# A change to a kernel

A Trainium2 kernel in raw Bass. Each change is traced through the code before it is run; then its result is given, and at the end why.

## The inputs

From the reference program:

~~~python
D_MODEL = 1024
BATCH = 1
SEQ = 256
DEPTH = 2
N_META = 16
BLOCK = 128
N_A_LAYERS = DEPTH // 2
N_B_LAYERS = DEPTH - N_A_LAYERS
CONV_WIDTH = 31
N_HEADS = 8
HEAD_DIM = D_MODEL // (2 * N_HEADS)
V_DIM = 2 * HEAD_DIM
ROT_DIM = HEAD_DIM // 4
ROPE_THETA = 500000.0
PEER_HEADS = 8
PEER_KEYS = 128
PEER_EXPERTS = PEER_KEYS * PEER_KEYS
PEER_HALF = 128
PEER_QDIM = 2 * PEER_HALF
PEER_TOPK = 16
PEER_CHUNK = 128
EPS = 1e-6
N_MIXERS = 3
HEAD_DIM_2 = 64
N_HEADS_2 = D_MODEL // HEAD_DIM_2
D_FF = 4 * D_MODEL
ROPE_THETA_2 = 10000.0
NORM_EPS = 1e-6
NEG_INF = -1e30
NSA_KV_GROUPS = 4
NSA_CMP_LEN = 32
NSA_CMP_STRIDE = 16
NSA_CMP_HIDDEN = 4 * HEAD_DIM_2
NSA_SEL_LEN = 64
NSA_TOP_N = 16
NSA_WINDOW = 512
NSA_SEL_QBLOCK = 32
NSA_FORCE_BONUS = 1000.0
FOX_QBLOCK = 128
SWA_KV_HEADS = 2
SWA_WINDOW = 128
BAND_QBLOCK = 128
N_LAYERS_A = len(range(0, DEPTH, N_MIXERS))
N_LAYERS_B = len(range(1, DEPTH, N_MIXERS))
N_LAYERS_C = len(range(2, DEPTH, N_MIXERS))
def setup_inputs(seed=0):
    out = dict(first_inputs(seed))
    for name, value in second_inputs(seed + 1).items():
        if name != "x":
            out[name + "_2"] = value
    return out
def setup_inputs(seed=0):
    import zlib
    import numpy as np
    out = dict(_drawn_inputs(seed))
    spreads = {}
    factors = {'a_norm_g': 8.0,
     'a_pw1_b': 3.706,
     'a_ln_g': 5.103,
     'a_ln_b': 3.687,
     'kv_norm_g': 6.938,
     'b_norm_g': 8.0,
     'b_lambda_k2': 3.258,
     'b_subln_g': 7.771,
     'f_norm_g': 8.0,
     'f_wq': 3.143,
     'f_subkey1': 3.248,
     'f_subkey2': 3.227,
     'f_u': 3.524,
     'f_v': 3.118,
     'final_norm_g': 5.728}
    for name, (base, spread) in spreads.items():
        noise = np.random.default_rng([zlib.crc32(name.encode()), seed]).standard_normal(out[name].shape)
        drawn = base * np.exp(spread * noise) if base else spread * noise
        out[name] = jnp.asarray(drawn.astype(out[name].dtype))
    for name, factor in factors.items():
        out[name] = (out[name] * factor).astype(out[name].dtype)
    return out
~~~

## The kernel

This version passes the check below. Parts that the changes do not touch are left out, as marked.

~~~python
from contextlib import ExitStack
import numpy as np
import concourse.bass as bass
from concourse import mybir
F32 = mybir.dt.float32
F32R = mybir.dt.float32r
U32 = mybir.dt.uint32
I32 = mybir.dt.int32
ALU = mybir.AluOpType
ACT = mybir.ActivationFunctionType
AX_X = mybir.AxisListType.X
P = 128
D = 1024
NC = D // P
META = 16
SEQ = 256
T0 = META + SEQ
NT = SEQ // P
CONV_W = 31
EPS = 1e-6
HEADS = 8
TOPK = 16
KEYS = 128
LAM_INIT = float(0.8 - 0.6 * np.exp(-0.3 * 1))
NEG = -1e30
# ... lines 26 to 31 left out
NCMP = (SEQ - CMP_L) // CMP_STEP + 1
GROUPS = 4
SCALE = 0.125
# ... lines 35 to 38 left out
NCAND = sum(na * nb for _, na, nb in CAND_ROWS)
# ... lines 40 to 56 left out
STAGES = [
# ... lines 58 to 65 left out
    ("dense", dict(chunks=2 * KEYS - EARLY[0], what="peer", tokens=SEQ, n=KEYS, early=EARLY[0], layer=0, meta=True,
                   finals=NC, joined=True)),
# ... lines 68 to 77 stand in the diff
    ("peer_select", dict(layer=1, tokens=SEQ)),
    ("dense", dict(chunks=2 * KEYS - EARLY[1], what="peer", tokens=SEQ, n=KEYS, early=EARLY[1], layer=1, finals=NC,
                   joined=True)),
# ... lines 81 to 94 left out
    ("norm", dict(gain="norm_g_2", gi=6, tokens=SEQ, squares=NC, of="halves", joined=True)),
    ("dense", dict(chunks=2 * FFC, what="mlp", tokens=SEQ, n=FFC, early=0, layer=0, gi=7, squares=NC, joined=True)),
    ("norm_add", dict(finals=NC // 2, joined=True)),
# ... lines 98 to 109 stand in the diff
        bars += not q.get("joined")
        squares_n += q.get("squares", 0)
# ... lines 112 to 118 left out
        rope_chunks += {"kv_proj": 8, "q_proj": 8, "nsa_proj": 14}.get(kind, 0)
        if kind == "dense":
# ... lines 121 to 129 stand in the diff
            picks += NT
        out.append(s)
# ... lines 132 to 135 left out
def build_program(nc, dram, spill, meta_dram, out):
    stages = lay_out_stages()
    with ExitStack() as ctx:
        def sb(name, shape, dt=F32):
            return ctx.enter_context(nc.sbuf_tensor(name, shape, dt))
        def sem(name):
            return ctx.enter_context(nc.semaphore(name))
        h = sb("h", [P, NC, T0])
        x_hi = sb("x_hi", [P, NC, T0], F32R)
        x_lo = sb("x_lo", [P, NC, T0], F32R)
# ... lines 146 to 159 left out
        small = sb("small", [P, 96])
# ... lines 161 to 166 left out
        arena = sb("arena", [P, ARENA])
        banks = ctx.enter_context(nc.psum_tensor("banks", [P, 8, 512], F32))
        cols = {}
        at = 0
# ... lines 171 to 173 left out
        ident, mean_w, iota = cols["ident"], cols["mean_w"], cols["iota"]
# ... lines 175 to 208 left out
        pv.at = max(pv.at, pq.at)
# ... lines 210 to 213 left out
        first = dict(tk, hit=hit0, code=pv(HEADS, NCAND), posf=pv(HEADS, TOPK), ex=pv(HEADS, TOPK))
# ... lines 215 to 217 left out
        pv.at = P * KEYS
        second = dict(tk, hit=pv(HEADS * TOPK, NCAND), code=pv(HEADS, NCAND), posf=pv(HEADS, TOPK), ex=pv(HEADS, TOPK))
# ... lines 220 to 235 left out
        av = Carve()
# ... lines 237 to 244 stand in the diff
        o_sq = av(NT, D)
        mo = o_sq.rearrange("p t n -> p (t n)").rearrange("p (c t) -> p c t", c=NC)
# ... lines 247 to 255 stand in the diff
            set_b[name] = arena[:, at:at + n]
# ... lines 257 to 261 left out
        at = cc_at
# ... lines 263 to 272 left out
        cc.at = (cc.at + 7) // 8 * 8
# ... lines 274 to 282 left out
        cc.at = max(cc.at, fz_end)
        rope_out = Carve(cc.at)(3, SEQ)
        pair_p = cc(3, 2 * SEQ)
        cc.at = (cc.at + 7) // 8 * 8
# ... lines 287 to 290 left out
        cc.at = max(cc.at, blocks_at + 2 * 2 * 2 * SEQ)
# ... lines 292 to 299 left out
        v_at = 4 * NC * SEQ
        fox_v_hi, fox_v_lo = rounded("fox_v_hi", v_at, 2, 8, 2, P), rounded("fox_v_lo", cmp_at, 2, 8, 2, P)
        nsa_v_hi, nsa_v_lo = rounded("nsa_v_hi", v_at, 2, 2, 2, 2, P), rounded("nsa_v_lo", v_at + 16 * P, 2, 2, 2, 2, P)
        mask_r = rounded("mask_r", v_at + 32 * P, 2 * SEQ)
        ident_r = rounded("ident_r", v_at + 32 * P + 2 * SEQ, P)
        assert v_at + 32 * P + 2 * SEQ + P <= 13024
        pair_pT = rounded("pair_pT", blocks_at, 2, 2, 2 * SEQ)
        kc_hi, kc_lo = rounded("kc_hi", cmp_at, 2, 32), rounded("kc_lo", cmp_at + 64, 2, 32)
        vc_hi, vc_lo = rounded("vc_hi", cmp_at + 128, 2, 4, P), rounded("vc_lo", cmp_at + 128 + NC * P, 2, 4, P)
        cmp_pT_hi = rounded("cmp_pT_hi", cmp_at + 128 + 2 * NC * P, 2, SEQ)
        cmp_pT_lo = rounded("cmp_pT_lo", cmp_at + 128 + 2 * NC * P + 2 * SEQ, 2, SEQ)
        decay = nc.alloc_sbuf_tensor_at("decay", [16, 2, 2 * SEQ], F32R, offset=arena_from + 4 * decay_at)
        pair_row_max, pair_neg_max, pair_row_sum, pair_coef_ = (att_small[:, i] for i in range(4))
# ... lines 313 to 325 stand in the diff
        x_scaled, x_hi_ready, x_lo_ready = sem("x_scaled"), sem("x_hi_ready"), sem("x_lo_ready")
# ... lines 327 to 360 left out
        raw_ready, rot_ready, cos_ready, rope_done = (sem(n) for n in ("raw_ready", "rot_ready", "cos_ready", "rope_done"))
# ... lines 362 to 367 left out
        act_ready, gated_ready = sem("act_ready"), sem("gated_ready")
# ... lines 369 to 375 stand in the diff
        pair_scored, pair_max, pair_exp, pair_coef = (sem(n) for n in ("pair_scored", "pair_max", "pair_exp", "pair_coef"))
        pair_scaled, pair_scaled_pool, pair_turned = (sem(n) for n in ("pair_scaled", "pair_scaled_pool", "pair_turned"))
        pair_hi, pair_lo, pair_weighed, out_hi, out_lo = (sem(n) for n in (
# ... lines 379 to 422 left out
            def mark(self, ins):
                ins.then_inc(self.sem, 1)
                self.n += 1
                return self.n
            def join(self, n=None):
                self.eng.wait_ge(self.sem, self.n if n is None else n)
            def link(self, ins):
                self.mark(ins)
                self.join()
# ... lines 432 to 497 left out
        def block_rows(eng, kv):
            src = (kcT, vcT)[kv]
            dst = blocks[kv].rearrange("p l (g c) -> p l g c", g=GROUPS)
            for g in range(GROUPS):
                rows = slice(64 * (g % 2), 64 * (g % 2) + 64)
                tokens = src[rows, g // 2].rearrange("p (c l f) -> p l f c", l=8, f=2)
                for par in range(2):
                    for half in range(2):
                        ins = eng.tensor_tensor(
                            dst[64 * par:64 * par + 64, 8 * half:8 * half + 8, g],
# ... lines 508 to 539 stand in the diff
                sp.dma_start(h[:, 2 * j:2 * j + 2, :], dram["x"][:, 2 * j:2 * j + 2]).then_inc(x_landed[j], 16)
# ... lines 541 to 597 left out
                def store(k, i=None):
                    sp.wait_ge(early_act_ready, plus(e0 + k + 1, i, 4))
                    sp.dma_start(spill[bass.ds(plus(k, i, 4), 1), :, 0:s["tokens"]].rearrange("a p n -> (a p) n"),
                                 early_act[:, k % 4, 0:s["tokens"]]).then_inc(spill_stored[k % 4], 16)
# ... lines 602 to 633 left out
        def _(pe):
# ... lines 635 to 638 left out
            def project(n, bank, tokens, i=None, x_run=None, parts=None):
                tk_ = tok_slice(tokens)
                for half in range(2):
                    pe.wait_ge(lo_ready, plus(2 * n + half + 1, i, 16))
                    for c in range(4):
                        cc_ = 4 * half + c
                        if x_run is not None:
                            pe.wait_ge(x_lo_ready, NC * x_run + cc_ + 1)
                        if parts is not None:
                            pe.wait_ge(parts[0], parts[1] + cc_ + 1)
                        mm = three(banks[:, bank, 0:tokens], lambda w: w[:, half_of(n, half), c * P:(c + 1) * P],
                                   x_hi[:, cc_, tk_], x_lo[:, cc_, tk_], cc_ == 0, cc_ == NC - 1)
                    mm.then_inc(half_used, 1)
# ... lines 652 to 680 left out
            def norm_twice(s):
# ... lines 682 to 688 left out
                spread_rstd(s["su0"] + 2, SEQ, rstd2_col, SEQ).then_inc(rstd_spread, 2)
# ... lines 690 to 699 left out
            def proj(s, tokens):
# ... lines 701 to 707 stand in the diff
# ... lines 708 to 714 left out
                tiles = peer_token_tiles(s["tokens"])
# ... lines 716 to 743 left out
                def turn(i):
                    pe.wait_ge(tile_picks, s["pt0"] + (len(tiles) if i else 1))
                    if i:
                        pe.wait_ge(picks_stored, s["pk0"] + i)
                    elif len(tiles) > NT:
                        pe.wait_ge(meta_x_ready, 1)
                    for j, src in enumerate((pk["k1"], pk["k2"], pk["gate"].rearrange("p a b -> p (a b)"))):
                        mm = pe.transpose(banks[:, 4, j * P:(j + 1) * P], src, ident)
                    mm.then_inc(picks_turned, 1)
# ... lines 753 to 892 left out
            def attend_pairs(s, units):
# ... lines 894 to 925 left out
                def turn(u):
                    pe.wait_ge(pair_scaled, p0 + u + 1)
                    pe.wait_ge(pair_scaled_pool, p0 + u + 1)
                    if u >= 2:
                        pe.wait_ge(pair_lo, p0 + u - 1)
                    for n, at in enumerate((SEQ + P, 0, SEQ)):
                        mm = pe.transpose(banks[:, 2 + u % 2, n * P:(n + 1) * P], pair_p[:, u % 3, at:at + P], ident)
                    mm.then_inc(pair_turned, 1)
                def weigh(u):
                    un = units[u]
                    pe.wait_ge(pair_lo, p0 + u + 1)
                    if un["first"] and un["chunk"] >= 2:
                        pe.wait_ge(out_lo, o0 + un["chunk"] - 1)
                    o = banks[:, 4 + un["chunk"] % 2, 0:SEQ]
                    first = un["first"]
                    if not fox and un["last"]:
                        if u == 3:
                            pe.wait_ge(cmp_pT_ready, 1)
                        pair, r = un["chunk"] // 4, un["chunk"] % 4
                        for v, p in ((vc_hi, cmp_pT_hi), (vc_hi, cmp_pT_lo), (vc_lo, cmp_pT_hi)):
                            pe.matmul(o, v[:, pair, r], p[:, pair], start=False, stop=False, skip_group_check=True)
                    for kt, (vh, vl) in enumerate(un["v"]):
                        at = SEQ if kt == 0 else 0
                        ph, pl = (pair_pT[:, u % 2, i, at:at + SEQ] for i in range(2))
                        for n, (v, p) in enumerate(((vh, ph), (vh, pl), (vl, ph))):
                            mm = pe.matmul(o, v, p, start=first, stop=un["last"] and kt == 1 and n == 2, skip_group_check=True)
                            first = False
                    mm.then_inc(pair_weighed, 1)
# ... lines 954 to 957 left out
                for u in range(len(units) + 3):
# ... lines 959 to 962 left out
                    if 2 <= u < len(units) + 2:
# ... lines 964 to 1012 stand in the diff
                        pe.wait_ge(bank_free, s["bf0"] + m - 3)
                    project(s["n0"] + m, m % 4, SEQ, x_run=s["x0"] - 1 if m == 0 else None)
# ... lines 1015 to 1020 left out
            for s in stages:
# ... lines 1022 to 1033 left out
                    proj_keep(s)
# ... lines 1035 to 1047 stand in the diff
            steps = Steps(act, act_step)
            def square(dst, src, n=1):
                act.activation(dst, src, ACT.Square).then_inc(squares_ready, n)
            def load_root_table():
                act.activation(small[:, 2:3], eps, ACT.Sqrt)
# ... lines 1053 to 1058 left out
            def norm_twice_roots(s):
                act.wait_ge(sum_ready, s["su0"] + 2)
# ... lines 1061 to 1152 left out
                tiles, e0 = peer_token_tiles(s["tokens"]), s["e0"]
# ... lines 1154 to 1161 left out
                    act.wait_ge(tile_scores, s["pt0"] + i + 1)
# ... lines 1163 to 1174 left out
                def store(g):
                    act.wait_ge(spread_summed, s["gg0"] + g + 1)
                    act.activation(arena[:, 256 * g:256 * (g + 1)], banks[:, g % 4, 0:256], ACT.Copy).then_inc(spread_stored, 1)
                def exps(i):
                    act.wait_ge(tops_ready, s["pt0"] + i + 1)
                    ex = tile_tk[i]["ex"]
                    act.activation(ex, ex, ACT.Exp).then_inc(exps_ready, 1)
# ... lines 1182 to 1338 left out
            def attend_pairs(s, units):
# ... lines 1340 to 1347 left out
                def exps(u):
                    act.wait_ge(pair_max, p0 + u + 1)
                    if u >= 3:
                        act.wait_ge(pair_turned, p0 + u - 2)
                    for t, n in enumerate((P, SEQ)):
                        ins = act.activation(pair_p[:, u % 3, t * SEQ:t * SEQ + n], banks[:, u % 2, t * SEQ:t * SEQ + n], ACT.Exp,
                                             bias=pair_neg_max[:, u % 3, t:t + 1], scale=SCALE,
                                             accum_out=pair_row_sum[:, u % 3, t:t + 1])
                    ins.then_inc(pair_exp, 1)
                def round_turned(u):
# ... lines 1358 to 1360 left out
                    act.activation(pair_pT[:, u % 2, 0, P:2 * SEQ], banks[:, 2 + u % 2, 0:3 * P], ACT.Copy).then_inc(pair_hi, 1)
                def round_out(u):
                    c = units[u]["chunk"]
                    act.wait_ge(pair_weighed, p0 + u + 1)
                    act.activation(x_hi[:, c, META:T0], banks[:, 4 + c % 2, 0:SEQ], ACT.Copy).then_inc(out_hi, 1)
                for u in range(len(units) + 4):
# ... lines 1367 to 1372 left out
                    if 2 <= u < len(units) + 2:
# ... lines 1374 to 1414 stand in the diff
                    act.wait_ge(half_used, 2 * (s["n0"] + m + 1))
                    dst = q_hi[:, m] if m < 8 else k_hi[:, m - 8]
                    act.activation(dst, banks[:, m % 4, 0:SEQ], ACT.Copy).then_inc(qk_hi, 1)
# ... lines 1418 to 1420 left out
                act.activation(fz[0:16, 2], fz[0:16, 1], ACT.Ln, bias=1.0).then_inc(forget_abs, 1)
                for m in range(16, 24):
                    follow(split_hi, act, s["n0"] + m)
                    if m == 18:
                        act.wait_ge(decay_split, 1)
                        act.activation(decay[:, 0].rearrange("p (a t) -> p a t", a=2),
                                       fz[0:16, 4].unsqueeze(1).broadcast_to([16, 2, SEQ]), ACT.Copy).then_inc(decay_hi, 1)
# ... lines 1428 to 1437 left out
            for s in stages:
# ... lines 1439 to 1449 left out
                elif kind == "q_proj":
# ... lines 1451 to 1463 stand in the diff
            steps = Steps(dve, dve_step)
# ... lines 1465 to 1527 left out
            def proj_add(s):
                tk_ = tok_slice(s["tokens"])
                for m in range(8):
# ... lines 1531 to 1533 left out
                    if s["bias"]:
                        ins = dve.scalar_tensor_tensor(out=dst, in0=src, scalar=vec("a_pw2_b", 0, m), in1=dst,
# ... lines 1536 to 1556 left out
                tiles = peer_token_tiles(s["tokens"])
                def tops(i):
                    t0, n = tiles[i]
                    k, nh, tk = s["pt0"] + i, tile_heads(t0), tile_tk[i]
# ... lines 1561 to 1563 left out
                    top16(P, lambda m: tile_scores_sb[i][:, m], tk["vals"], tk["idx"], tk["rest"], 2 * nh)\
# ... lines 1565 to 1579 left out
                        dve.wait_ge(tile_scores, s["pt0"] + len(tiles))
# ... lines 1581 to 1586 left out
                    k, nh, tk = s["pt0"] + i, tile_heads(t0), tile_tk[i]
# ... lines 1588 to 1737 left out
            def kv_proj(s):
# ... lines 1739 to 1741 left out
                dve.wait_ge(x_lo_ready, NC * b["x0"])
# ... lines 1743 to 1749 left out
            def q_proj(s):
                for j in range(2):
                    steps.link(dve.tensor_tensor(lam_tmp[:, j], lam_vecs[:, 2 * j], lam_vecs[:, 2 * j + 1], ALU.mult))
                dve.reduce_sum(lam_sum, lam_tmp, AX_X).then_inc(lam_sums, 1)
                rope(s, 8, SEQ, lambda m: qT[:, m], set_b["rope_sin"][:, META:T0])
# ... lines 1755 to 1760 stand in the diff
# ... lines 1761 to 1775 left out
            def nsa_compress(s):
# ... lines 1777 to 1800 left out
            def attend_pairs(s, units):
# ... lines 1802 to 1828 left out
                def maxima(u):
                    dve.wait_ge(pair_scored, p0 + u + 1)
                    steps.link(dve.reduce_max(pair_row_max[:, u % 3], banks[:, u % 2, :].rearrange("p (t k) -> p t k", t=2), AX_X))
                    dve.tensor_scalar(pair_neg_max[:, u % 3], pair_row_max[:, u % 3], -SCALE, None, ALU.mult).then_inc(pair_max, 1)
# ... lines 1833 to 1855 left out
                for u in range(len(units) + 4):
# ... lines 1857 to 1864 left out
                    if 2 <= u < len(units) + 2:
# ... lines 1866 to 1917 stand in the diff
                    hi, lo = (q_hi[:, m], q_lo[:, m]) if m < 8 else (k_hi[:, m - 8], k_lo[:, m - 8])
                    dve.wait_ge(qk_hi, m + 1)
                    dve.tensor_tensor(lo, banks[:, m % 4, 0:SEQ], hi.bitcast(F32), ALU.subtract).then_inc(bank_free, 1)
# ... lines 1921 to 1926 left out
                dve.tensor_scalar(fz[0:16, 4], fz[0:16, 2], -1.0 / SCALE, None, ALU.mult).then_inc(decay_split, 1)
# ... lines 1928 to 1950 left out
            for s in stages:
# ... lines 1952 to 1956 left out
# ... lines 1957 to 1963 stand in the diff
                    for m in range(s["chunks"]):
# ... lines 1965 to 1968 left out
# ... lines 1969 to 1975 stand in the diff
            steps = Steps(pool, pool_step)
            def remainder(s):
                tk_ = tok_slice(s.get("tokens", T0))
                for c in range(NC):
                    pool.wait_ge(x_hi_ready, NC * s["x0"] + c + 1)
                    pool.tensor_tensor(x_lo[:, c, tk_], squares[:, c, tk_], x_hi[:, c, tk_].bitcast(F32), ALU.subtract)\
                        .then_inc(x_lo_ready, 1)
            def presum(s):
                tk_ = tok_slice(s.get("tokens", SEQ))
                for c in range(1, NC - 2):
                    pool.wait_ge(squares_ready, s["sq0"] + c + 1)
                    ins = pool.tensor_tensor(squares[:, 0, tk_], squares[:, 0, tk_], squares[:, c, tk_], ALU.add)
# ... lines 1988 to 1990 left out
            def norm_add(s):
# ... lines 1992 to 2022 left out
            def peer_topk(s):
                tiles = peer_token_tiles(s["tokens"])
                def codes(i):
# ... lines 2026 to 2032 left out
                    for a, na, nb in CAND_ROWS:
                        o = tk["code"][:, :, at:at + na * nb].rearrange("p h (a b) -> p h a b", b=nb)
                        ins = pool.tensor_tensor(o, f[:, :, 0, a:a + na].unsqueeze(3).broadcast_to([P, nh, na, nb]),
# ... lines 2036 to 2038 left out
                def hits(i):
                    k, tk = s["pt0"] + i, tile_tk[i]
# ... lines 2041 to 2043 left out
                    for hd in range(HEADS):
                        code = tk["code"][:, hd].unsqueeze(1).broadcast_to([P, TOPK, NCAND])
                        ins = pool.tensor_tensor(hit4[:, hd], hit4[:, hd], code, ALU.mult)
# ... lines 2047 to 2143 left out
def rope_constants(rotated, half, theta, n_tokens, first=0):
# ... lines 2145 to 2158 left out
    ident = np.eye(P, dtype=np.float32)
    iota = np.broadcast_to(np.arange(P, dtype=np.float32), (P, P))
    tri = np.where(q[None, :] <= q[:, None], 0.0, NEG).astype(np.float32)
# ... lines 2162 to 2172 left out
    return tuple(np.ascontiguousarray(x, dtype=np.float32) for x in (a, b, cc))
def kernel(**inputs):
# ... lines 2175 to 2184 left out
    arrays = {}
# ... lines 2186 to 2191 left out
    arrays["const_c"] = np.concatenate([
        arrays["const_c"], nsa[:, 2560:2608].reshape(NC, P, 48).transpose(1, 0, 2).reshape(P, -1),
        fox[:, 3072:3088].reshape(NC, P, 16).transpose(1, 0, 2).reshape(P, -1)], axis=1)
# ... lines 2195 to 2201 stand in the diff
    pos = g["nsa_cmp_pos_2"][0].reshape(2, 16, 2, 64).transpose(3, 0, 2, 1)
    arrays["cmp_pos"] = np.concatenate([pos, pos], axis=0)
# ... lines 2204 to 2236 left out
    for (kind, k), a in streams.items():
# ... lines 2238 to 2245 left out
~~~

## The check

Each version is built for the chip and then run in the instruction-level simulator with its race detector on. The run must end, and the outputs must be finite and agree with the reference within bounds. A version can fail by a data race, a semaphore race, a deadlock, NaN or inf, wrong values, a read of memory that it has not written, or a refusal by the build. The simulator fills memory that was never written with NaN and refuses most reads of bytes that still belong to an earlier tile. The race detector takes semaphore waits and drains, with what follows from them, as order. Queue order serves between TensorE's matmuls and transposes, except in the row-tile case below; on another engine it does not order a compute instruction's write after an earlier compute instruction's read, whatever the distance. It also counts as data races, when nothing orders them, two engines on one PSUM bank and 32-partition quadrant, reads included; two matmuls from different row tiles of one tiling mode into one bank and quadrant; and two Pool instructions in which different Q7 cores both read or both write the same 16 partitions, the cores being counted from each operand's start partition. A wait on an engine's compute instruction covers its earlier compute instructions. Most reads of SBUF or PSUM bytes last written under another tensor's name are refused, padding included.

## Change 1, to the kernel above

~~~diff
--- before.py
+++ after.py
@@ -68,10 +68,8 @@
     ("norm", dict(gain="kv_norm_g", gi=0, tokens=T0, squares=NC, of="pairs", joined=True)),
     ("kv_proj", dict(chunks=16, joined=True)),
     ("norm", dict(gain="b_norm_g", gi=0, tokens=SEQ, of="same", joined=True)),
-    ("q_proj", dict(chunks=8)),
-    ("diff_attn", dict()),
-    ("subln", dict()),
-    ("turn_out", dict()),
+    ("q_proj", dict(chunks=8, joined=True)),
+    ("diff_attn", dict(joined=True)),
     ("proj_add", dict(chunks=8, src="ot", bias=False, tokens=SEQ, squares=NC, joined=True)),
     ("norm", dict(gain="f_norm_g", gi=1, tokens=SEQ, of="added", joined=True)),
     ("peer_query", dict(chunks=16, layer=1, tokens=SEQ)),
@@ -98,12 +96,12 @@
 ]
 def lay_out_stages():
     out, n, seen = [], 0, {}
-    bank_frees = rope_chunks = dense_steps = fused_steps = units = peer_tiles = gate_groups = early = picks = 0
+    bank_frees = rope_chunks = dense_steps = fused_steps = peer_tiles = gate_groups = early = picks = 0
     pairs = pair_chunks = 0
     bars = squares_n = sums = presums = finals = pool_finals = kept = x_runs = 0
     for at, (kind, q) in enumerate(STAGES):
         s = dict(q, kind=kind, at=at, n0=n, k=seen.get(kind, 0), bf0=bank_frees, r0=rope_chunks, d0=dense_steps, a0=fused_steps, e0=early,
-                 u0=units, pt0=peer_tiles, gg0=gate_groups, pk0=picks, bar=bars, sq0=squares_n, su0=sums, ps0=presums, hf0=finals, hp0=pool_finals,
+                 pt0=peer_tiles, gg0=gate_groups, pk0=picks, bar=bars, sq0=squares_n, su0=sums, ps0=presums, hf0=finals, hp0=pool_finals,
                  mo0=kept, x0=x_runs, p0=pairs, o0=pair_chunks)
         seen[kind] = s["k"] + 1
         n += q.get("chunks", 0)
@@ -121,9 +119,8 @@
             dense_steps += q["n"]
             fused_steps += q["n"] - q["early"]
             early += q["early"]
-        units += {"diff_attn": 16}.get(kind, 0)
         pairs += {"nsa_attn": 32, "fox_attn": 16}.get(kind, 0)
-        pair_chunks += NC if kind in ("nsa_attn", "fox_attn") else 0
+        pair_chunks += NC if kind in ("diff_attn", "nsa_attn", "fox_attn") else 0
         if kind == "peer_select":
             peer_tiles += len(peer_token_tiles(q["tokens"]))
             gate_groups += SEQ // 2
@@ -237,8 +234,9 @@
         qT = av(NC, SEQ)
         kT = av(NC, T0)
         v_tok = av(3, D)
-        probs = av(2, 3 * T0)
-        probsT = av(2, 1024)
+        probs = av(3, 2, T0)
+        probsT = av(2, 3 * P)
+        square_out = av(P)
         o_tok = av(NT, D)
         raw = av(2, T0)
         rot = av(2, T0)
@@ -247,9 +245,10 @@
         cb_at = av.at
         const_b = av(sum(n for _, n in CONST_B))
         lam_vecs = av(4, 64)
-        subln_gain = av(P)
+        subln_gain = av(1)
         lam_tmp = av(2, 64)
-        lam_mix = av(P)
+        recips = av(2 * HEADS, 2)
+        ratios = av(2 * HEADS)
         set_b = {}
         at = cb_at
         for name, n in CONST_B:
@@ -313,13 +312,11 @@
         cmp_max, cmp_sum, cmp_coef = (cmp_small[:, i] for i in range(3))
         eps = small[:, 0:1]
         lam_sum, lam_exp, neg_lam = small[:, 2:4], small[:, 4:6], small[:, 6:7]
-        row_max = small[:, 8:16].rearrange("p (a m) -> p a m", a=2)
-        neg_max = small[:, 16:24].rearrange("p (a m) -> p a m", a=2)
-        row_sum = small[:, 24:36].rearrange("p (a m) -> p a m", a=3)
-        coef = small[:, 36:44].rearrange("p (a m) -> p a m", a=2)
+        row_max = small[:, 8:14].rearrange("p (a m) -> p a m", a=3)
+        neg_max = small[:, 16:22].rearrange("p (a m) -> p a m", a=3)
+        row_sum = small[:, 24:30].rearrange("p (a m) -> p a m", a=3)
         sub_ss, sub_root, sub_rstd = (small[:, 44 + 16 * i:60 + 16 * i] for i in range(3))
         scan_ones = small[0:16, 1:2]
-        o_mix = lam_mix
         chunk_landed = [sem(f"chunk_landed{i}") for i in range(CHUNK_SLOTS)]
         hi_ready, lo_ready = sem("hi_ready"), sem("lo_ready")
         half_used = sem("half_used")
@@ -369,7 +366,8 @@
         scores_ready, max_ready, exp_done, turned, turned_stored, av_done, mixed = (sem(n) for n in (
             "scores_ready", "max_ready", "exp_done", "turned", "turned_stored", "av_done", "mixed"))
         out_turned, out_hi_ready = sem("out_turned"), sem("out_hi_ready")
-        sub_squared, sub_root_ready = sem("sub_squared"), sem("sub_root_ready")
+        sub_squared, sub_root_ready, sub_scaled = sem("sub_squared"), sem("sub_root_ready"), sem("sub_scaled")
+        maps_mixed, o_kept = sem("maps_mixed"), sem("o_kept")
         rope_lo = sem("rope_lo")
         rope_hi, qk_hi, zeros_set, masks_rounded = sem("rope_hi"), sem("qk_hi"), sem("zeros_set"), sem("masks_rounded")
         v_hi_ready, decay_hi, decay_split = sem("v_hi_ready"), sem("decay_hi"), sem("decay_split")
@@ -508,32 +506,11 @@
                             tokens[:, :, par, half:half + NCMP],
                             cmp_pos[rows, kv, par, 8 * half:8 * half + 8].unsqueeze(2).broadcast_to([64, 8, NCMP]), ALU.add)
             return ins
-        def attention_units(kind):
-            units = []
-            def map_(u, i, q, k, nk, bank, col, add):
-                e = probs[:, u % 2, i * T0:i * T0 + nk]
-                return dict(q=q, k=k, nk=nk, bank=bank, col=col, add=add, e=e, i=i)
-            if kind == "diff_attn":
-                for t in range(NT):
-                    for hd in range(HEADS):
-                        u = len(units)
-                        nk = META + P * (t + 1)
-                        maps = [map_(u, c, qT[64 * c:64 * c + 64, hd, t * P:(t + 1) * P], kT[64 * c:64 * c + 64, hd, 0:nk],
-                                     nk, c, 0, [(ident, set_b["tri"], nk - P, P)]) for c in range(2)]
-                        turns, stores, vals = [], [], [[], []]
-                        full = nk // P
-                        for c in range(2):
-                            for kt in range(full + 1):
-                                kn = P if kt < full else META
-                                bank, col = (0, (c * full + kt) * P) if kt < full else (1, c * P)
-                                turns.append((maps[c]["e"][:, kt * P:kt * P + kn], kn, bank, col))
-                                vals[c].append((probsT[0:kn, u % 2, 512 * bank + col:512 * bank + col + P],
-                                                v_tok[0:kn, kt, hd * P:(hd + 1) * P]))
-                        stores = [(P, 0, 2 * full * P), (META, 1, 2 * P)]
-                        units.append(dict(kind=kind, tile=t, maps=maps, turns=turns, stores=stores, values=vals, width=P,
-                                          maxes=[(banks[:, 2 * (u % 2):2 * (u % 2) + 2, 0:nk], 0, 2)],
-                                          out=o_tok[:, t, hd * P:(hd + 1) * P], nmaps=2))
-            return units
+        def diff_unit(u):
+            t, hd = u // HEADS, u % HEADS
+            nk = META + P * (t + 1)
+            keys = [(kt * P, min(P, nk - kt * P)) for kt in range(t + 2)]
+            return t, hd, nk, keys
         @block.sync
         def _(sp):
             for j in range(NC // 2):
@@ -701,7 +678,8 @@
                 for m in range(s["chunks"]):
                     if m >= 4:
                         pe.wait_ge(bank_free, s["bf0"] + m - 3)
-                    project(s["n0"] + m, m % 4, tokens, x_run=s["x0"] - 1 if m == 0 else None)
+                    attended = (out_lo, s["o0"] - NC) if m == 0 and s.get("src") == "ot" else None
+                    project(s["n0"] + m, m % 4, tokens, x_run=s["x0"] - 1 if m == 0 and attended is None else None, parts=attended)
                 if s["kind"] == "proj_add":
                     sum_presummed(s, tokens)
             def proj_keep(s):
@@ -964,49 +942,49 @@
                         turn(u - 2)
                     if u >= 3:
                         weigh(u - 3)
-            def attend(s, units):
-                u0 = s["u0"]
+            def attend_diff(s):
+                n_units = NT * HEADS
                 def scores(u):
+                    t, hd, nk, _ = diff_unit(u)
                     if u >= 2:
-                        pe.wait_ge(exp_done, u0 + u - 1)
-                    for mp in units[u]["maps"]:
-                        o = banks[:, 2 * (u % 2) + mp["bank"], mp["col"]:mp["col"] + mp["nk"]]
-                        mm = pe.matmul(o, mp["q"], mp["k"], start=True, stop=not mp["add"], skip_group_check=True)
-                        for j, (lhsT, rhs, c0, w) in enumerate(mp["add"]):
-                            mm = pe.matmul(o[:, c0:c0 + w], lhsT, rhs, start=False, stop=j == len(mp["add"]) - 1,
-                                           skip_group_check=True)
+                        pe.wait_ge(exp_done, u - 1)
+                    for c in range(2):
+                        o, rows = banks[:, 2 * (u % 2) + c, 0:nk], slice(64 * c, 64 * c + 64)
+                        pe.matmul(o, qT[rows, hd, t * P:(t + 1) * P], kT[rows, hd, 0:nk], start=True, stop=False,
+                                  skip_group_check=True)
+                        mm = pe.matmul(o[:, nk - P:nk], ident, set_b["tri"], start=False, stop=True, skip_group_check=True)
                     mm.then_inc(scores_ready, 1)
                 def turn(u):
-                    pe.wait_ge(exp_done, u0 + u + 1)
-                    if u >= 1:
-                        pe.wait_ge(turned_stored, u0 + u)
-                    for (src, kn, bank, col) in units[u]["turns"]:
-                        mm = pe.transpose(banks[0:kn, 4 + bank, col:col + P], src, ident)
+                    pe.wait_ge(maps_mixed, u + 1)
+                    for kt, (k0, kn) in enumerate(diff_unit(u)[3]):
+                        at = kt * P if kn == P else 2 * P
+                        mm = pe.transpose(banks[0:kn, 4 + u % 2, at:at + P], probs[:, u % 3, 0, k0:k0 + kn], ident)
                     mm.then_inc(turned, 1)
                 def weigh(u):
-                    pe.wait_ge(turned_stored, u0 + u + 1)
+                    _, hd, _, keys = diff_unit(u)
+                    pe.wait_ge(turned_stored, u + 1)
                     if u >= 2:
-                        pe.wait_ge(mixed, u0 + u - 1)
-                    for i, parts in enumerate(units[u]["values"]):
-                        for j, (lhsT, v) in enumerate(parts):
-                            w = units[u]["width"]
-                            mm = pe.matmul(banks[:, 6 + u % 2, i * w:(i + 1) * w], lhsT, v, start=j == 0,
-                                           stop=j == len(parts) - 1, skip_group_check=True)
+                        pe.wait_ge(o_kept, u - 1)
+                    for kt, (k0, kn) in enumerate(keys):
+                        at = kt * P if kn == P else 2 * P
+                        mm = pe.matmul(banks[:, 6 + u % 2, 0:P], probsT[0:kn, u % 2, at:at + P], v_tok[0:kn, kt, hd * P:(hd + 1) * P],
+                                       start=kt == 0, stop=kn < P, skip_group_check=True)
                     mm.then_inc(av_done, 1)
-                for u in range(len(units) + 2):
-                    if u < len(units):
+                pe.wait_ge(rope_done, s["r0"])
+                for u in range(n_units + 3):
+                    if u < n_units:
                         scores(u)
-                    if 1 <= u <= len(units):
-                        turn(u - 1)
-                    if u >= 2:
-                        weigh(u - 2)
-            def turn_out(s):
-                for i in range(NT):
-                    for half in range(2):
-                        for c in range(4 * half, 4 * half + 4):
-                            mm = pe.transpose(banks[:, 2 * i + half, (c % 4) * P:(c % 4 + 1) * P],
-                                              o_tok[:, i, c * P:(c + 1) * P], ident)
-                        mm.then_inc(out_turned, 1)
+                    if 2 <= u < n_units + 2:
+                        turn(u - 2)
+                    if u >= 3:
+                        weigh(u - 3)
+                for half in range(2):
+                    for t in range(NT):
+                        pe.wait_ge(sub_scaled, 2 * half + t + 1)
+                        for hd in range(4 * half, 4 * half + 4):
+                            at = (hd % 2) * SEQ + t * P
+                            mm = pe.transpose(banks[:, hd // 2, at:at + P], o_tok[:, t, hd * P:(hd + 1) * P], ident)
+                    mm.then_inc(out_turned, 1)
             def fox_proj(s):
                 for m in range(16):
                     if m >= 4:
@@ -1035,13 +1013,13 @@
                 elif kind == "peer_query":
                     proj(s, s["tokens"])
                 elif kind == "diff_attn":
-                    attend(s, attention_units(kind))
+                    attend_diff(s)
                 elif kind in ("nsa_attn", "fox_attn"):
                     attend_pairs(s, pair_units(kind))
                 else:
                     dict(peer_select=peer_select, dense=dense, kv_proj=kv_proj, q_proj=q_proj,
-                         nsa_proj=nsa_proj, nsa_compress=nsa_compress, turn_out=turn_out, fox_proj=fox_proj,
-                         subln=lambda s: None, conv_taps=lambda s: None, norm_add=lambda s: None)[kind](s)
+                         nsa_proj=nsa_proj, nsa_compress=nsa_compress, fox_proj=fox_proj,
+                         conv_taps=lambda s: None, norm_add=lambda s: None)[kind](s)
                 end_stage(pe, s)
         @block.scalar
         def _(act):
@@ -1374,41 +1352,45 @@
                         round_turned(u - 2)
                     if u >= 4 and units[u - 4]["last"]:
                         round_out(u - 4)
-            def attend(s, units):
-                u0 = s["u0"]
+            def attend_diff(s):
+                n_units = NT * HEADS
+                def exps(u):
+                    nk = diff_unit(u)[2]
+                    act.wait_ge(max_ready, u + 1)
+                    if u >= 3:
+                        act.wait_ge(turned, u - 2)
+                    for c in range(2):
+                        ins = act.activation(probs[:, u % 3, c, 0:nk], banks[:, 2 * (u % 2) + c, 0:nk], ACT.Exp,
+                                             bias=neg_max[:, u % 3, c:c + 1], scale=SCALE, accum_out=row_sum[:, u % 3, c:c + 1])
+                    ins.then_inc(exp_done, 1)
                 def store(u):
-                    act.wait_ge(turned, u0 + u + 1)
+                    full = (u // HEADS + 1) * P
+                    act.wait_ge(turned, u + 1)
                     if u >= 2:
-                        act.wait_ge(av_done, u0 + u - 1)
-                    for rows, bank, width in units[u]["stores"]:
-                        ins = act.activation(probsT[0:rows, u % 2, 512 * bank:512 * bank + width],
-                                             banks[0:rows, 4 + bank, 0:width], ACT.Copy)
-                    ins.then_inc(turned_stored, 1)
-                for u in range(len(units) + 1):
-                    if u < len(units):
-                        act.wait_ge(max_ready, u0 + u + 1)
-                        if u >= 2:
-                            act.wait_ge(turned, u0 + u - 1)
-                        if u >= 3:
-                            act.wait_ge(mixed, u0 + u - 2)
-                        for mp in units[u]["maps"]:
-                            i = mp["i"]
-                            ins = act.activation(mp["e"], banks[:, 2 * (u % 2) + mp["bank"], mp["col"]:mp["col"] + mp["nk"]],
-                                                 ACT.Exp, bias=neg_max[:, u % 2, i:i + 1], scale=SCALE,
-                                                 accum_out=row_sum[:, u % 3, i:i + 1])
-                        ins.then_inc(exp_done, 1)
+                        act.wait_ge(av_done, u - 1)
+                    act.activation(probsT[:, u % 2, 0:full], banks[:, 4 + u % 2, 0:full], ACT.Copy)
+                    act.activation(probsT[0:META, u % 2, 2 * P:3 * P], banks[0:META, 4 + u % 2, 2 * P:3 * P], ACT.Copy)                       .then_inc(turned_stored, 1)
+                def square_sum(u):
+                    t, hd = diff_unit(u)[0:2]
+                    act.wait_ge(o_kept, u + 1)
                     if u >= 1:
-                        store(u - 1)
-            def subln(s):
-                act.wait_ge(sub_squared, 1)
+                        act.wait_ge(sub_squared, u)
+                    act.activation(square_out, o_tok[:, t, hd * P:(hd + 1) * P], ACT.Square, accum_out=sub_ss[:, u:u + 1]).then_inc(sub_squared, 1)
+                for u in range(n_units + 3):
+                    if u < n_units:
+                        exps(u)
+                    if u == n_units:
+                        load_root_table()
+                    if 2 <= u < n_units + 2:
+                        store(u - 2)
+                    if u >= 3:
+                        square_sum(u - 3)
+                act.wait_ge(sub_squared, n_units)
                 act.activation(sub_root, sub_ss, ACT.Sqrt, bias=eps, scale=1.0 / P).then_inc(sub_root_ready, 1)
-            def turn_out(s):
-                for i in range(NT):
-                    for half in range(2):
-                        act.wait_ge(out_turned, 4 * s["k"] + 2 * i + half + 1)
-                        act.activation(x_hi[:, 4 * half:4 * half + 4, META + i * P:META + (i + 1) * P],
-                                       banks[:, 2 * i + half, :].rearrange("p (c t) -> p c t", c=4), ACT.Copy)\
-                           .then_inc(out_hi_ready, 1)
+                for b in range(4):
+                    act.wait_ge(out_turned, b // 2 + 1)
+                    act.activation(x_hi[:, 2 * b:2 * b + 2, META:T0], banks[:, b, :].rearrange("p (c t) -> p c t", c=2), ACT.Copy,
+                                   scale=subln_gain).then_inc(out_hi, 2)
             def fox_proj(s):
                 for m in range(16):
                     follow(split_hi, act, s["n0"] + m)
@@ -1451,13 +1433,13 @@
                     rope(s, s["n0"], 8, SEQ)
                     diff_lambda()
                 elif kind == "diff_attn":
-                    attend(s, attention_units(kind))
+                    attend_diff(s)
                 elif kind in ("nsa_attn", "fox_attn"):
                     attend_pairs(s, pair_units(kind))
                 else:
                     dict(conv_in=conv_in, peer_select=peer_select, dense=dense, kv_proj=kv_proj,
-                         nsa_proj=nsa_proj, nsa_compress=nsa_compress, turn_out=turn_out, fox_proj=fox_proj,
-                         subln=subln, norm_add=lambda s: None, conv_taps=conv_taps_)[kind](s)
+                         nsa_proj=nsa_proj, nsa_compress=nsa_compress, fox_proj=fox_proj,
+                         norm_add=lambda s: None, conv_taps=conv_taps_)[kind](s)
                 end_stage(act, s)
         @block.vector
         def _(dve):
@@ -1755,6 +1737,7 @@
                 dve.wait_ge(lam_exps, 1)
                 steps.link(dve.tensor_tensor(neg_lam, lam_exp[:, 1:2], lam_exp[:, 0:1], ALU.subtract))
                 steps.link(dve.tensor_scalar(neg_lam, neg_lam, -LAM_INIT, None, ALU.add))
+                steps.link(dve.tensor_scalar(subln_gain, subln_gain, 1.0 - LAM_INIT, None, ALU.mult))
             def nsa_proj(s):
                 dve.wait_ge(consts_c_landed, 80)
                 tk_ = tok_slice(SEQ)
@@ -1866,52 +1849,49 @@
                         turned_rest(u - 2)
                     if u >= 4 and units[u - 4]["last"]:
                         out_rest(u - 4)
-            def attend(s, units):
-                u0 = s["u0"]
+            def attend_diff(s):
+                n_units = NT * HEADS
+                def maxima(u):
+                    nk = diff_unit(u)[2]
+                    dve.wait_ge(scores_ready, u + 1)
+                    steps.link(dve.reduce_max(row_max[:, u % 3], banks[:, 2 * (u % 2):2 * (u % 2) + 2, 0:nk], AX_X))
+                    dve.tensor_scalar(neg_max[:, u % 3], row_max[:, u % 3], -SCALE, None, ALU.mult).then_inc(max_ready, 1)
                 def mix(u):
-                    un = units[u]
-                    n, w = un["nmaps"], un["width"]
-                    part = lambda i: banks[:, 6 + u % 2, i * w:(i + 1) * w]
-                    cf, sums = coef[:, u % 2, 0:n], row_sum[:, u % 3, 0:n]
-                    dve.wait_ge(av_done, u0 + u + 1)
-                    steps.link(dve.reciprocal(cf, sums))
-                    steps.link(dve.tensor_tensor(cf[:, 1:2], cf[:, 1:2], neg_lam, ALU.mult))
-                    steps.link(dve.tensor_scalar(o_mix, part(1), cf[:, 1:2], None, ALU.mult))
-                    ins = dve.scalar_tensor_tensor(out=un["out"], in0=part(0), scalar=cf[:, 0:1], in1=o_mix,
-                                                   op0=ALU.mult, op1=ALU.add)
-                    ins.then_inc(mixed, 1)
-                for u in range(len(units) + 2):
-                    if u < len(units):
-                        un = units[u]
-                        dve.wait_ge(scores_ready, u0 + u + 1)
-                        if u >= 2:
-                            dve.wait_ge(exp_done, u0 + u - 1)
-                        for src, c0, n in un["maxes"]:
-                            steps.mark(dve.reduce_max(row_max[:, u % 2, c0:c0 + n], src, AX_X))
-                        steps.join()
-                        n = un["nmaps"]
-                        dve.tensor_scalar(neg_max[:, u % 2, 0:n], row_max[:, u % 2, 0:n], -SCALE, None, ALU.mult)\
-                           .then_inc(max_ready, 1)
-                    if u >= 2:
-                        mix(u - 2)
-            def subln(s):
-                o3 = o_tok.rearrange("p t (h e) -> p (t h) e", h=HEADS)
-                sq3 = o_sq.rearrange("p t (h e) -> p (t h) e", h=HEADS)
-                full = [P, NT * HEADS, P]
-                steps.link(dve.tensor_tensor(sq3, o3, o3, ALU.mult))
-                dve.reduce_sum(sub_ss, sq3, AX_X).then_inc(sub_squared, 1)
+                    nk = diff_unit(u)[2]
+                    dve.wait_ge(exp_done, u + 1)
+                    steps.link(dve.reciprocal(recips[:, u], row_sum[:, u % 3]))
+                    steps.link(dve.tensor_scalar(ratios[:, u:u + 1], recips[:, u, 1:2], row_sum[:, u % 3, 0:1], neg_lam,
+                                                 ALU.mult, ALU.mult))
+                    first, second = (probs[:, u % 3, c, 0:nk] for c in range(2))
+                    dve.scalar_tensor_tensor(out=first, in0=second, scalar=ratios[:, u:u + 1], in1=first,
+                                             op0=ALU.mult, op1=ALU.add).then_inc(maps_mixed, 1)
+                def keep_out(u):
+                    t, hd = diff_unit(u)[0:2]
+                    dve.wait_ge(av_done, u + 1)
+                    dve.tensor_scalar(o_tok[:, t, hd * P:(hd + 1) * P], banks[:, 6 + u % 2, 0:P], recips[:, u, 0:1], None, ALU.mult)\
+                       .then_inc(o_kept, 1)
+                for u in range(n_units + 3):
+                    if u < n_units:
+                        maxima(u)
+                    if 1 <= u < n_units + 1:
+                        mix(u - 1)
+                    if u >= 3:
+                        keep_out(u - 3)
                 dve.wait_ge(sub_root_ready, 1)
                 steps.link(dve.reciprocal(sub_rstd, sub_root))
-                steps.link(dve.tensor_scalar(lam_tmp.rearrange("p a b -> p (a b)"), subln_gain, 1.0 - LAM_INIT, None, ALU.mult))
-                steps.link(dve.tensor_tensor(o3, o3, sub_rstd.unsqueeze(2).broadcast_to(full), ALU.mult))
-                steps.link(dve.tensor_tensor(o3, o3, lam_tmp.rearrange("p a b -> p (a b)").unsqueeze(1).broadcast_to(full), ALU.mult))
-            def turn_out(s):
-                for i in range(NT):
-                    for half in range(2):
-                        cs, ts = slice(4 * half, 4 * half + 4), slice(META + i * P, META + (i + 1) * P)
-                        dve.wait_ge(out_hi_ready, 4 * s["k"] + 2 * i + half + 1)
-                        dve.tensor_tensor(x_lo[:, cs, ts], banks[:, 2 * i + half, :].rearrange("p (c t) -> p c t", c=4),
-                                          x_hi[:, cs, ts].bitcast(F32), ALU.subtract)
+                dve.wait_ge(o_kept, n_units)
+                for half in range(2):
+                    for t in range(NT):
+                        o = o_tok[:, t, half * 512:(half + 1) * 512].rearrange("p (h e) -> p h e", e=P)
+                        at = t * HEADS + 4 * half
+                        dve.tensor_tensor(o, o, sub_rstd[:, at:at + 4].unsqueeze(2).broadcast_to([P, 4, P]), ALU.mult)\
+                           .then_inc(sub_scaled, 1)
+                for b in range(4):
+                    dve.wait_ge(out_hi, 2 * b + 2)
+                    dve.scalar_tensor_tensor(out=x_lo[:, 2 * b:2 * b + 2, META:T0],
+                                             in0=banks[:, b, :].rearrange("p (c t) -> p c t", c=2), scalar=subln_gain,
+                                             in1=x_hi[:, 2 * b:2 * b + 2, META:T0].bitcast(F32),
+                                             op0=ALU.mult, op1=ALU.subtract).then_inc(out_lo, 2)
             def fox_proj(s):
                 for m in range(16):
                     follow(split_lo, dve, s["n0"] + m)
@@ -1957,7 +1937,7 @@
                 elif kind == "norm_add":
                     norm_add(s)
                 elif kind == "diff_attn":
-                    attend(s, attention_units(kind))
+                    attend_diff(s)
                 elif kind in ("nsa_attn", "fox_attn"):
                     attend_pairs(s, pair_units(kind))
                 elif kind in ("proj_keep", "peer_query"):
@@ -1969,7 +1949,7 @@
                 else:
                     dict(conv_in=conv_in, layernorm=layernorm, peer_select=peer_select, dense=dense,
                          kv_proj=kv_proj, q_proj=q_proj, nsa_proj=nsa_proj, nsa_compress=nsa_compress,
-                         fox_proj=fox_proj, subln=subln, proj_add=proj_add, turn_out=turn_out)[kind](s)
+                         fox_proj=fox_proj, proj_add=proj_add)[kind](s)
                 end_stage(dve, s)
         @block.gpsimd
         def _(pool):
@@ -2195,7 +2175,7 @@
     arrays["forget_b"] = g["fox_b_f_2"].reshape(16, 1)
     lam = np.stack([g[f"b_lambda_{n}"][0] for n in ("q1", "k1", "q2", "k2")])
     arrays["lam_vecs"] = np.repeat(lam[None], P, axis=0)
-    arrays["subln_gain"] = np.repeat(g["b_subln_g"], P, axis=0)
+    arrays["subln_gain"] = g["b_subln_g"].reshape(P, 1)
     w2 = g["nsa_cmp_w2_2"][0].reshape(2, 2, P, 64)
     arrays["cmp_w2"] = w2.transpose(2, 0, 1, 3)
     arrays["cmp_w2d"] = np.concatenate([w2[0], w2[0]], axis=2).transpose(1, 0, 2)
~~~

### Trace

1. Hunks in order.
- STAGES: `q_proj` and `diff_attn` become joined; `subln` and `turn_out` go.
- `lay_out_stages`: `u0` goes; `pair_chunks` gains NC for `diff_attn`.
- Arena: `probs` [3,2,272], `probsT` [2,384], new `square_out`, `subln_gain` one column, `recips`, `ratios`; `lam_mix` goes.
- `small`: three slots for `row_max`, `neg_max`, `row_sum`.
- Semaphores: `sub_scaled`, `maps_mixed`, `o_kept` are added.
- `diff_unit` replaces `attention_units`.
- PE: `proj` waits on `out_lo` parts; `attend_diff` uses banks 0-3 scores, 4-5 turns, 6-7 values, 0-3 final transposes.
- ACT: exps, store, square sums, root, `x_hi`.
- DVE: gain scaling, maxima, mix, keep_out, normalisation, `x_lo`.
- Host: `subln_gain` becomes [P,1].

2. Units. u=0 gives t=0, nk=144, keys (0,128),(128,16). u=8 gives t=1, nk=272, keys (0,128),(128,128),(256,16). Turned tiles go to columns 0, 128 and always 256 for the 16-row tail. `store` copies `full`=128 or 256 columns on all partitions, and rows 0:16 of columns 256:384. `weigh` reads exactly those, with start on kt=0 and stop on the tail. No unwritten probsT byte is read.

3. Entry without the barrier. Does scores(0) overtake q_proj? PE executes `pe.wait_ge(rope_done, s["r0"])`; r0 includes 8 from kv_proj and 8 from q_proj. The increment lines of `rope` are left out. By the printed counts this names the last q chunk. v_tok is first read in weigh(0), after `turned_stored` from ACT and `maps_mixed` from DVE, so older writes of either engine are covered.

4. Score banks. scores(2) writes banks 0,1 after `exp_done` >= 1, thus exps(0) has ended, and maxima(0) precedes it through `max_ready`. scores(15) waits 14, exps(13). DVE and ACT read one pair only in sequence, while PE writes the other pair.

5. Probs slots. exps(3) writes slot 0 after `turned` >= 1. turn(0) followed `maps_mixed` >= 1, so mix(0) is complete, with its reads of row_sum slot 0. exps(15) waits 13, turn(12), the same slot. neg_max slot 0 is rewritten by maxima(3); DVE has passed mix(1), which waited `exp_done` >= 2, covering exps(0). row_max is ordered by the same chain.

6. Turn banks. turn(2) writes bank 4 with a wait on `maps_mixed` only. Is store(0) finished? PE program order has weigh(0) at trip 3 and turn(2) at trip 4. weigh(0) waited `turned_stored` >= 1. For turn(15), trip 17, weigh(13) in trip 16 waited 14. The removed explicit wait is thus replaced.

7. Values. store(2) rewrites probsT slot 0 after `av_done` >= 1. weigh(2) rewrites bank 6 after `o_kept` >= 1. keep_out(0) reads it after `av_done` >= 1. Different banks serve 4-5 and 6-7, leaving no simultaneous pair of engines.

8. Deadlock by trips. Trip 3: PE scores(3) needs exp_done 2; turn(1) needs mix(1), DVE trip 2; weigh(0) needs store(0), ACT trip 2, which needs turn(0), PE trip 2. DVE trip 3 does maxima(3), mix(2), keep_out(0). mix(2) needs exps(2), already allowed. ACT trip 3 does exps(3) needing turned 1, store(1), square_sum(0). Every dependency points backwards or across in an acyclic order. At the tail, trips 16 to 18 drain with load_root_table at 16.

9. Arithmetic. ratio = recip1 * sum0 * neg_lam; the map is p0 + ratio*p1, later times recip0: p0/s0 - lam*p1/s1. Two [P,1] scalars are both fp32 and so share a dtype, as the Trainium skill's VectorE page asks. In-place output matches its input elementwise. `reciprocal` and ratio are linked before their readers.

10. `load_root_table` writes small[:,2:3], which is lam_sum column 0. Its reader finished before `lam_exps`, then neg_lam, then the max_ready waits of ACT. That overlap is ordered, and neg_lam at column 6 is untouched.

11. Square sums: square_out is rewritten after `sub_squared` >= u. sub_ss column u = 8t+hd agrees with sub_rstd at t*8+4*half. DVE scales o_tok only after `sub_root_ready`, itself after all 16 sums, so ACT no longer reads it.

12. Final transposes: half 0 fills banks 0,1, half 1 banks 2,3, with two heads of 256 tokens each. ACT waits 1,1,2,2. DVE waits out_hi 2,4,6,8 before sharing a bank. The partition is the feature within the head, so a [P,1] gain fits. x_lo = bank*gain - x_hi is consistent.

13. proj_add: o0 = 8, so parts = (out_lo, 0). The chunk waits run 1..8 against values 2,4,6,8. The first write to bank 0 follows out_lo >= 1, which only DVE's read of bank 0 meets. Banks 1 to 3 are written after m=0, past value 8. The next pair stage, `nsa_attn`, starts at o0 = 8, matching the total of eight that the increments add.

14. The arena shifts. Old: probs end 8928, probsT 10976, o_tok 13024, raw, rot 14112, o_sq. New: probsT 9696, square_out 9824, o_tok 11872, raw 12416, rot 12960, o_sq and mo from 12960. The rounded tensors end at 8192+4096+512+128 = 12928, below mo. However raw and rot (11872 to 12960) now lie over nsa_v_lo, mask_r and ident_r. The constant 13024 was precisely raw's old start. If nsa_proj's rope uses `raw` and `rot` while those rounded tensors are live, this fails. The lines of that rope and of the rounding are left out, so this stays open.

15. Gain: DVE scales it in q_proj after reading lam_vecs. The wait on its own DMA is left out. The const_b move from 16160 to 15008 also meets only unseen loading gates. The arena shrinks overall, so space is not at risk.

16. Weighing: every printed handshake closes. The riskiest new access in printed code is turn(u) into bank 4+u%2, closed by weigh's `pe.wait_ge(turned_stored, u + 1)` one trip earlier. The moved raw/rot over the rounded NSA tensors is the main reservation, but no printed line shows them in use together. The forecast is a pass with limited confidence.

Verdict before the run: it passes the check (chance of passing: 57 in 100).

### Result

The version failed with a data race.

~~~text
RaceCondition: Single-core race (core 0)
WRITE(arena) without proper synchronization with prior op WRITE(nsa_v_lo_56) which is Pool instruction #501, but this WRITE is only synchronized with Pool instructions through #499.
Prior Instruction I-25428 :  PL Memset out=[dt.float32@nsa_v_lo_56_set:[[2048, 128], [1, 2048]]] mode=Const constant=0 
Current Instruction I-16241 : ACT Activation wait:S[half_used]>=1074 out=[dt.float32@arena_set+11872:[[32768, 128], [1, 256]]] in=[dt.float32@banks_set:[[4096, 128], [1, 256]], 0, 1, 0] func=ActivationFunctionType.Copy  update:S[raw_ready]++1
~~~

## Trying a fix

Step 14 located this fault. The ACT copy at `arena_set+11872` fills columns 11872 to 12127 of `raw`; `nsa_v_lo` covers 10240 to 12287, zeroed by Pool #501. The smaller `probsT` moved `raw` and `rot` down. They must start at 13024 again, above the rounded tensors.

~~~diff
--- before.py
+++ after.py
@@ -239,4 +239,5 @@
         square_out = av(P)
         o_tok = av(NT, D)
+        av.at = max(av.at, 13024)
         raw = av(2, T0)
         rot = av(2, T0)
~~~

`raw`, `rot`, `o_sq`, `mo` and `const_b` return to the addresses of the passing version, and the rounded tensors end at 12928, below `raw`. The columns after `const_b` total 433 against 640 before, so space should suffice. The remaining risk is a later race or a wrong value behind this stop, likely in left-out lines that follow the removed barriers or the shifted end of `av`. The failing wait lies past the new attention, which favours a pass. Chance of passing: 84 in 100.

The patched version passed the check.

The run confirms that moving `raw` and `rot` above the rounded tensors cures the race; the patched version was not run on a chip. No order is added. The patch gives up the 1152 columns saved ahead of `raw`. "They must start at 13024 again" is false: any start from 12928 clears `ident_r`. The `assert` still compares with a literal and would be better tied to `raw`'s start.

## Why change 1 failed

The checker asks for a wait that covers the earlier write between two engines' writes to the same bytes, whatever tensor names they carry. ACT's order reached Pool through #499 only. Before the change the addresses kept the two apart: the rounded tensors end at 12928, and `raw` began at 13024. The old `assert` still passed after `raw` had moved.

A chip could be harmed too: the Trainium skill's architecture overview calls unsynced concurrent access to the same memory by independent engines a real hazard. Likely either order does damage: the late copy spoils zeros, or the late memset spoils raw values (not run).

The trace in hindsight. Step 14 computed the fault and then let it go: "raw and rot (11872 to 12960) now lie over nsa_v_lo, mask_r and ident_r", followed by "this stays open". Step 16 then forecast a pass on the ground that "no printed line shows them in use together".

It was assumed that the two uses might be apart in time. The printed code spoke against that. `rope_chunks += {"kv_proj": 8, "q_proj": 8, "nsa_proj": 14}` gives the NSA projection rope chunks, and `raw_ready`, `rot_ready` are likely the rope's semaphores. `zeros_set` and `masks_rounded` likely name preparation of just such tensors. The assert, whose bound 13024 the step itself recognised as `raw`'s old start, states the protection that the change removed.

The handshakes of steps 4 to 8, 12 and 13 concern the new attention and do not bear on the moved scratch. The patched version leaves them as they were and passes.

To carry over. When a change resizes a buffer in a sequential carve, recompute the start of each later buffer against every tensor placed there by a fixed offset, and check what any assert with a literal bound was protecting. An overlap where a printed count gives one user work in the stage that likely prepares the other deserves to decide the forecast.
